# A change to a kernel

A Trainium2 kernel in raw Bass. Each change is traced through the code before it is run; then its result is given, and at the end why.

## The inputs

From the reference program:

~~~python
D_MODEL = 1024
BATCH = 1
SEQ = 1024
DEPTH = 1
CHUNK = 64
Q_BLOCK = 128
HEAD_DIM = 64
N_HEADS_A = 8
N_HEADS_B = 8
IDX_HEADS = 8
IDX_DIM = 64
TOPK_MAX = 256
ROPE_DIM = HEAD_DIM // 4
ROPE_THETA = 500000.0
N_GROUPS = 4
EXPERTS_PER_GROUP = 8
N_EXPERTS = N_GROUPS * EXPERTS_PER_GROUP
TOPK_IN_GROUP = 2
D_EXPERT = 512
EXPERT_BLOCK = 128
RMS_EPS = 1e-6
NEG_INF = -1e30
ATTN_SCALE = HEAD_DIM ** -0.5
IDX_SCALE = IDX_DIM ** -0.5
W_IN_SPLITS = (N_HEADS_A * HEAD_DIM, HEAD_DIM, HEAD_DIM, IDX_HEADS * IDX_DIM, IDX_DIM, IDX_HEADS,
               N_HEADS_B * HEAD_DIM, N_HEADS_B * HEAD_DIM, N_HEADS_B * HEAD_DIM, N_HEADS_B,
               D_MODEL, D_MODEL)
W_IN_COLS = sum(W_IN_SPLITS)
kernel_name = 'hybrid_dsa_fox_hiermoe_adaln_block'
_drawn_inputs = setup_inputs
def setup_inputs(seed: int = 0) -> dict:
    key = jax.random.key(seed)
    ks = jax.random.split(key, 24)
    L, D = DEPTH, D_MODEL
    def nrm(k, shape, scale):
        return jax.random.normal(k, shape, jnp.float32) * scale
    x = nrm(ks[0], (BATCH, SEQ, D), 1.0)
    c = nrm(ks[1], (BATCH, D), 1.0)
    start = jax.random.randint(ks[2], (BATCH, 1), 0, 64, dtype=jnp.int32) * CHUNK
    positions = (start + jnp.arange(SEQ, dtype=jnp.int32)[None, :]).astype(jnp.int32)
    return {
        'x': x,
        'c': c,
        'positions': positions,
        'w_mod': nrm(ks[3], (L, D, 6 * D), D ** -0.5),
        'b_mod': nrm(ks[4], (L, 6 * D), 0.02),
        'g_mix': 1.0 + nrm(ks[5], (L, D), 0.02),
        'w_in': nrm(ks[6], (L, D, W_IN_COLS), D ** -0.5),
        'b_forget': 2.0 + nrm(ks[7], (L, N_HEADS_B), 0.5),
        'w_out_a': nrm(ks[8], (L, N_HEADS_A * HEAD_DIM, D), (N_HEADS_A * HEAD_DIM) ** -0.5),
        'w_out_b': nrm(ks[9], (L, N_HEADS_B * HEAD_DIM, D), (N_HEADS_B * HEAD_DIM) ** -0.5),
        'w_out': nrm(ks[10], (L, D, D), D ** -0.5),
        'g_ffn': 1.0 + nrm(ks[11], (L, D), 0.02),
        'w_group': nrm(ks[12], (L, D, N_GROUPS), D ** -0.5),
        'b_group': nrm(ks[13], (L, N_GROUPS), 0.01),
        'w_router': nrm(ks[14], (L, D, N_EXPERTS), D ** -0.5),
        'b_router': nrm(ks[15], (L, N_EXPERTS), 0.01),
        'w_e_gate': nrm(ks[16], (L, N_EXPERTS, D, D_EXPERT), D ** -0.5),
        'w_e_up': nrm(ks[17], (L, N_EXPERTS, D, D_EXPERT), D ** -0.5),
        'w_e_down': nrm(ks[18], (L, N_EXPERTS, D_EXPERT, D), D_EXPERT ** -0.5),
        'g_final': 1.0 + nrm(ks[19], (D,), 0.02),
    }
def setup_inputs(seed=0):
    import zlib
    import numpy as np
    out = dict(_drawn_inputs(seed))
    spreads = {}
    factors = {'b_group': 6.754, 'b_router': 4.293, 'g_final': 2.839}
    for name, (base, spread) in spreads.items():
        noise = np.random.default_rng([zlib.crc32(name.encode()), seed]).standard_normal(out[name].shape)
        drawn = base * np.exp(spread * noise) if base else spread * noise
        out[name] = __import__('jax').numpy.asarray(drawn.astype(out[name].dtype))
    for name, factor in factors.items():
        out[name] = (out[name] * factor).astype(out[name].dtype)
    return out
~~~

## The kernel

This version passes the check below. Parts that the changes do not touch are left out, as marked.

~~~python
from contextlib import ExitStack
import numpy as np
import concourse.bass as bass
from concourse import mybir
F32 = mybir.dt.float32
F32R = mybir.dt.float32r
BF16 = mybir.dt.bfloat16
F16 = mybir.dt.float16
I32 = mybir.dt.int32
ALU = mybir.AluOpType
ACT = mybir.ActivationFunctionType
AX = mybir.AxisListType
ds = bass.ds
P = 128
D = 1024
S = 1024
KT = D // P
TT = S // P
HD = 64
NH = 8
PAIRS = NH // 2
# ... lines 22 to 27 left out
NE = NG * EPG
FE = 512
NSEL = 2
NT = 2
TB = P // NT
DQ = D // NT
FQ = FE // NT
NX = DQ // P
NH_T = FQ // P
AHEAD = 2 * NT
SETS = 3
BLOCKS = (S * NSEL // TB + NE + AHEAD - 1) // AHEAD * AHEAD
RUN = S // TB
ROWS = BLOCKS + AHEAD
# ... lines 42 to 44 left out
U = 1024
C_QA, C_KA, C_VA, C_QI, C_KI, C_WI = 0, 512, 576, 640, 1152, 1216
C_QB, C_KB, C_VB, C_F, C_GA, C_GB = 1224, 1736, 2248, 2760, 2768, 3792
P_KI, P_WI, P_F, P_KA, P_VA, P_N = 0, 64, 72, 80, 144, 208
W_KA, W_QI, W_KI, W_F, W_N = 0, 128, 640, 712, 720
# ... lines 50 to 54 left out
UNITS = [("b", p, b) for p in range(PAIRS) for b in range(TT - 1, -1, -1)]
UNITS += [("a", p, b) for p in range(PAIRS) for k in range(TT // 2) for b in (TT - 1 - k, k)]
N_B, N_U = PAIRS * TT, 2 * PAIRS * TT
TILES = [b for _, _, b in UNITS[N_B:N_B + TT]]
LEAD = 3
PJ_AT = {0: 0, 1: 1, 2: 2, 3: 3, 5: 4, 7: 5}
SCORE_PAIRS = (TT - TOPK // P) * NH // 2
PIECE_AFTER = [0, 0, 0, 0, 3, 5, 7, 9, 11, 13, 15, 17, 18, 20, 22, 23]
BITS = 31
# ... lines 64 to 69 stand in the diff
GROUP_AT = [0]
TURN_AT = [0]
for _n in range(N_U):
    GROUP_AT.append(GROUP_AT[-1] + len(key_groups(_n)))
    TURN_AT.append(TURN_AT[-1] + len(key_groups(_n)) + (N_B - TT < _n <= N_B))
def qa_turn_at(i):
    return TURN_AT[N_B - TT + 2 + i] - 1
class Tally:
    def __init__(self, sem):
        self.sem, self.n, self.i, self.per, self.n0 = sem, 0, None, 0, 0
    def up(self, ins, by=1):
        ins.then_inc(self.sem, by)
        self.n += by
        return self.now()
    def now(self):
        return self.n if self.i is None else self.i * self.per + self.n
    def enter(self, i, per):
        self.i, self.per, self.n0 = i, per, self.n
    def leave(self, rounds):
        assert self.n - self.n0 == self.per, (self.n - self.n0, self.per)
        self.n = self.n0 + self.per * rounds
        self.i = None
def build(nc, x, c, positions, w_mod, b_mod, g_mix, w_in, b_forget, w_out_a, w_out_b, w_out, g_ffn,
          w_group, b_group, w_router, b_router, w_e_gate, w_e_up, w_e_down, g_final, out):
    w_in_v = w_in[0].rearrange("(t p) n -> p t n", p=P)
# ... lines 95 to 98 left out
    h2_q = h2_d.rearrange("s (q d) -> (s q) d", q=NT)
    y_q = y_d.rearrange("s (q d) -> (s q) d", q=NT)
    cum_d = nc.dram_tensor("cum_rows", (NH, S), F32).ap()
    with ExitStack() as ctx:
# ... lines 103 to 112 left out
        rounded = [sb(f"rounded{u}", [P, U], F32R) for u in range(51)]
        def at(u, n, shape=None):
            a = arena[:, int(u * U):int(u * U) + n]
            if shape is not None:
                names = " ".join(f"a{k}" for k in range(len(shape)))
                a = a.rearrange(f"p ({names}) -> p {names}", **{f"a{k}": s for k, s in enumerate(shape)})
            return a
        ps = ctx.enter_context(nc.psum_tensor("ps", [P, 8, 512], F32))
# ... lines 121 to 140 left out
        hT = at(0, 8 * U, [KT, S])
# ... lines 142 to 179 left out
        wB = [at(u, U, [KT, P]) for u in (15, 13, 41)]
        lg_b = [[at(u, U) for u in s] for s in ((30, 31), (32, 33), (34, 35), (36, 14))]
# ... lines 182 to 188 stand in the diff
        wqa = [at(8 + k / 2, 512) for k in range(6)] + [at(50, 512), at(50.5, 512)]
        atm = [at(41 + z / 2, 512, [NH, HD]) for z in range(2)]
        art = [at(15.5 + z / 4, 256, [2, NH, ROPE]) for z in range(2)]
        qaT = [at(u, 2 * U, [2, S]) for u in (21, 27)]
        bmb = at(8, 4 * U, [4, D])
        gffn = at(12, U)
# ... lines 195 to 207 stand in the diff
        h2 = [at(49 + z, U) for z in range(2)]
        h2T = [at(24 + z, U, [KT, P]) for z in range(2)]
# ... lines 210 to 263 left out
        wo_in = [sem(f"wo_in{z}") for z in range(2)]
        g_ps = sem("g_ps")
        yab_ps = sem("yab_ps")
        g_exp = sem("g_exp")
        mg_done = sem("mg_done")
        wout_in = [sem(f"wout_in{c}") for c in range(4)]
        hhi_ok = sem("hhi_ok")
        hlo_ok = sem("hlo_ok")
        whi_ok = sem("whi_ok")
        wlo_ok = sem("wlo_ok")
# ... lines 274 to 331 left out
        lg_done = sem("lg_done")
        p_done = sem("p_done")
        t_done = sem("t_done")
        pt_copied = sem("pt_copied")
        pv_done = sem("pv_done")
        o_done = sem("o_done")
# ... lines 338 to 350 left out
        dve_chain = sem("dve_chain")
# ... lines 352 to 393 left out
        def _(sp):
# ... lines 395 to 403 left out
            for k in range(2):
                kts = slice(4 * k, 4 * k + 4)
                sp.dma_start(wcat[:, kts, 0:W_F], w_in_v[:, kts, C_KA:C_KA + W_F]).then_inc(wi_in[k], 16)
            sp.dma_start(wcat[:, :, W_F:W_N], w_in_v[:, :, C_F:C_F + NH], allow_slow_non_contiguous=True).then_inc(bmb_in, 16)
            sp.dma_start(wB[0], w_in_v[:, :, C_QB:C_QB + P]).then_inc(wb_in[0], 16)
# ... lines 409 to 414 left out
            for j in range(1, 3):
# ... lines 416 to 419 left out
                sp.dma_start(wB[j], w_in_v[:, :, (C_QB, C_KB, C_VB)[j]:(C_QB, C_KB, C_VB)[j] + P]).then_inc(wb_in[j], 16)
            for kt in range(0, KT, 2):
                sp.dma_start((at(8, 3 * U, [6, 512]) if kt < 6 else at(50, U, [2, 512]))[:, kt % 6:kt % 6 + 2, :],
                             w_in_v[:, kt:kt + 2, C_QA:C_QA + 512]).then_inc(wqa_in, 16)
# ... lines 424 to 429 left out
            def weights_b(p, j):
                col = (C_QB, C_KB, C_VB)[j] + p * P
                sp.dma_start(wB[j], w_in_v[:, :, col:col + P]).then_inc(wb_in[j], 16)
# ... lines 433 to 435 left out
            for p in range(PAIRS - 1):
# ... lines 437 to 439 left out
                if p >= 1:
                    sp.wait_ge(lg_done, 2 * TT * p)
# ... lines 442 to 444 left out
            sp.wait_ge(lg_done, 2 * (N_B + TT))
            sp.wait_ge(qa_ps, TT)
# ... lines 447 to 471 stand in the diff
            sp.dma_start(wgr[:, :, NG:NG + NE], w_router[0].rearrange("(t q) n -> q t n", q=P), allow_slow_non_contiguous=True).then_inc(r_in, 16)
            sp.dma_start(bgr[:, 0:NG], b_group[0:1, :].to_broadcast([P, NG])).then_inc(r_in, 16)
            sp.dma_start(bgr[:, NG:NG + NE], b_router[0:1, :].to_broadcast([P, NE])).then_inc(r_in, 16)
            def weights_gu(c, e):
                for q in range(NT):
                    for j, w in enumerate((w_e_gate, w_e_up)):
                        sp.dma_start(w_gu[c][:, j, q * NX:(q + 1) * NX, :],
                                     w[0, ORDER[e]].rearrange("(q p t) n -> q p t n", q=NT, p=P)[q]).then_inc(wgu_in[c][q], 16)
            def weights_dn(c, e):
# ... lines 481 to 487 stand in the diff
                sp.dma_start(y_d[t * P:(t + 1) * P, :], x1[:, t, :]).then_inc(x1_out, 16)
# ... lines 489 to 519 left out
        def _(pool):
            chain = Tally(pool_chain)
            def link(ins):
                pool.wait_ge(pool_chain, chain.up(ins))
# ... lines 524 to 538 left out
            for t in range(TT):
# ... lines 540 to 542 left out
                for j, col in enumerate((P_KI, P_KA)):
# ... lines 544 to 548 left out
                pool.wait_ge(pool_chain, chain.now())
# ... lines 550 to 554 left out
            for n in range(N_B):
# ... lines 556 to 558 left out
                else:
                    pool.wait_ge(lg_done, 2 * n)
                for z in range(2):
# ... lines 562 to 568 stand in the diff
            chain.up(pool.memset(oneb, 1.0))
            link(pool.memset(later, 1.0))
# ... lines 571 to 574 left out
            chain.up(pool.iota(iq, [[0, NT], [1, TB]], base=0, channel_multiplier=0, allow_small_or_imprecise_dtypes=True))
            chain.up(pool.iota(trash, [[1, 1]], base=S * NT + NT, channel_multiplier=1, allow_small_or_imprecise_dtypes=True))
# ... lines 577 to 581 left out
            def gather(b, q):
                pool.tensor_copy(idx_g[q], table[:, ds(b, 1), 0]).then_inc(idxg_ok, 1)
# ... lines 584 to 586 left out
            def scatter_rows(b, q):
                pool.tensor_copy(idx_s[q], table[:, ds(b, 1), 1:3].rearrange("p o f -> p (o f)")).then_inc(idxs_ok, 1)
# ... lines 589 to 597 left out
            with pool.Fori(0, BLOCKS // AHEAD) as i:
# ... lines 599 to 617 left out
        def _(act):
            act.wait_ge(mrow_ps, 1)
            act.activation(sil, ps[:, 7, 16:16 + KT], ACT.Exp, scale=-1.0).then_inc(silu_e, 1)
# ... lines 621 to 625 left out
            def turned_x(t):
                act.wait_ge(xt_ps, 2 * t + 1)
                act.activation(hT[:, 0:4, t * P:(t + 1) * P], ps[:, 2 * t % 6, :].rearrange("p (j m) -> p j m", j=4), ACT.Copy).then_inc(xt_act, 1)
# ... lines 629 to 637 left out
            for i, bank in enumerate((6, 4)):
                act.wait_ge(mrow_ps, i + 3)
                act.activation(mrow[i][0:1, :], ps[0:1, bank, :], ACT.Copy).then_inc(mrow_ok, 1)
            act.wait_ge(mod1_ok, 2)
            act.wait_ge(xt_dve, TT)
            for kt in (0, 3, 6):
                act.activation(hT[:, kt, :], hT[:, kt, :], ACT.Identity, bias=sh1[:, kt:kt + 1], scale=a1[:, kt:kt + 1]).then_inc(xt_act, 1)
            act.wait_ge(ang_ok, 1)
            act.activation(sin2[:, :, 0, :], angr, ACT.Sin).then_inc(sin_ok, 1)
            act.activation(cos2[:, :, 0, :], angr, ACT.Sin, scale=0.5).then_inc(sin_ok, 1)
            act.wait_ge(consts, 3)
            def project_out(t):
# ... lines 650 to 654 left out
                first, second = ps[:, 2 + t % 2, :], ps[:, t % 2, 0:W_N - 512]
                q_rows = qtm[t % 2].rearrange("p h d -> p (h d)")
                act.activation(kraw[t % 2][:, P_KI:P_KA], second[:, W_KI - 512:W_N - 512], ACT.Copy).then_inc(q_copied, 1)
                act.activation(kraw[t % 2][:, P_KA:P_N], first[:, W_KA:W_QI], ACT.Copy).then_inc(q_copied, 1)
                act.activation(q_rows[:, 0:512 - W_QI], first[:, W_QI:512], ACT.Copy).then_inc(q_copied, 1)
                act.activation(q_rows[:, 512 - W_QI:512], second[:, 0:W_KI - 512], ACT.Copy).then_inc(q_copied, 1)
            def turned_out(t):
                act.wait_ge(it_ps, t + 1)
                act.activation(qiT[:, :, t * P:(t + 1) * P], ps[:, 4 + t % 2, :].rearrange("p (j m) -> p j m", j=4),
                               ACT.Copy).then_inc(it_copied, 1)
                act.activation(kT[:, :, t * P:(t + 1) * P], ps[:, 6 + t % 2, 0:2 * P].rearrange("p (j m) -> p j m", j=2),
                               ACT.Copy).then_inc(it_copied, 1)
# ... lines 667 to 672 left out
            act.activation(fl, fe, ACT.Exp, scale=-1.0).then_inc(f_exp, 1)
            act.wait_ge(f_exp, 1)
            act.activation(fe, fl, ACT.Ln, bias=1.0).then_inc(f_ln, 1)
            def positive(n):
# ... lines 677 to 681 left out
                act.activation(relu[n % 2][:, 0:w], ps[:, b:b + 2, :].rearrange("p a b -> p (a b)")[:, 0:w], ACT.Relu,
                               scale=float(HD ** -0.5)).then_inc(relu_ok, 1)
            def pj_evac(p, g):
                act.wait_ge(pj_ps, 6 * p + g + 1)
                j, half = g // 2, g % 2
                if p == 0 and g == 4:
                    act.wait_ge(acc_ok, 10)
                if j < 2:
                    dst = raw[p % 2][j][:, half * 512:(half + 1) * 512]
                else:
                    dst = vall[p % 2][:, 4 * half:4 * half + 4, :].rearrange("q a n -> q (a n)")
                act.activation(dst, ps[:, 7, :], ACT.Copy, scale=float(HD ** -0.5) if j == 1 else 1.0).then_inc(pj_out, 1)
            def exps(n):
                b = UNITS[n][2]
                for z in range(2):
                    buf, u = logits(n)[z][:, 0:WB[b]], 2 * (n % TT) + z
                    act.wait_ge(lg_done, 2 * n + z + 1)
                    act.activation(buf, buf, ACT.Exp, bias=nmax[:, u:u + 1], scale=-1.0, accum_out=rs[:, u:u + 1]).then_inc(p_done, 1)
            def scaled(n, z):
# ... lines 701 to 703 left out
                act.activation(buf, buf, ACT.Copy, scale=rinv[:, u:u + 1]).then_inc(n_done, 1)
            def turned(n, f):
                g, k, keys = GROUP_AT[n] + f, TURN_AT[n] + f, key_groups(n)[f]
                act.wait_ge(t_done, k + 1)
                if g >= 4:
                    act.wait_ge(pv_done, g - 3)
                act.activation(pT_of(n, g)[:, 0:2 * len(keys) * P], ps[:, 4 + k % 2, 0:2 * len(keys) * P], ACT.Copy).then_inc(pt_copied, 1)
            def qa_copy(i):
                act.wait_ge(qa_ps, i + 1)
                if i >= 2:
                    act.wait_ge(t_done, qa_turn_at(i - 2) + 1)
                act.activation(atm[i % 2].rearrange("p h d -> p (h d)"), ps[:, 7, :], ACT.Copy).then_inc(qa_tm, 1)
            def qa_turned(i):
                k, t = qa_turn_at(i), TILES[i]
                act.wait_ge(t_done, k + 1)
# ... lines 719 to 730 stand in the diff
                    if n == 2 * PIECE_AFTER[4 * g + 3] + 1 + (g > 0):
                        pj_evac(0, g)
            pj_evac(0, 3)
            for n in range(-LEAD, N_U):
                if 1 <= n <= N_B:
                    _, p, b = UNITS[n - 1]
                    act.wait_ge(pv_done, GROUP_AT[n])
                    act.activation(oT[1][p][:, b * P:(b + 1) * P], ps[:, 6, 0:P], ACT.Copy).then_inc(o_done, 1)
                left = [0, 1] if 0 <= n + LEAD - 1 < N_B else []
# ... lines 740 to 746 left out
                if N_B - TT < n <= N_B:
                    qa_turned(n - (N_B - TT) - 1)
                if n + LEAD < N_U:
                    exps(n + LEAD)
                if -3 <= n < -1:
                    pj_evac(0, n + 7)
                elif 0 <= n < N_B - TT and n % TT in PJ_AT:
# ... lines 754 to 781 stand in the diff
                    if t >= 1:
                        act.wait_ge(sq2_ok, t)
# ... lines 784 to 786 left out
                if t >= 1:
                    u = t - 1
                    for h in range(2):
# ... lines 790 to 792 left out
                        act.activation(h2T[u % 2][:, 4 * h:4 * h + 4, :].rearrange("q a n -> q (a n)"), ps[:, 4 + h, :], ACT.Copy).then_inc(h2t_ok, 1)
            act.wait_ge(g_sub, 1)
            act.activation(ex4, ex4, ACT.Exp).then_inc(g_e, 1)
            act.wait_ge(d_sub, 1)
            act.activation(ee, ee, ACT.Exp).then_inc(d_e, 1)
            act.wait_ge(used_ok, 1)
            used = act.value_load(n_used[0:1, :], min_val=1, max_val=BLOCKS)
            def xt_copy(b):
                act.wait_ge(rows_ps, b + 1)
                act.activation(xT.rearrange("q a n -> q (a n)"), ps[:, 0, 0:DQ], ACT.Copy).then_inc(xt_c, 1)
            def gate_exp(b, z):
                act.wait_ge(gu_ps, b + 1)
                act.activation(sg[z], ps[:, 2, 0:FQ], ACT.Exp, scale=-1.0).then_inc(gexp_e, 1)
            def hid_turned(b):
                act.wait_ge(ht_ps, b + 1)
                act.activation(hidT.rearrange("q a n -> q (a n)"), ps[:, 4, 0:FQ], ACT.Copy).then_inc(ht_ok, 1)
            def row_copy(q, n):
                act.wait_ge(xg_in[q], n)
                act.activation(xrow, xg[q], ACT.Copy).then_inc(xg_ok, 1)
# ... lines 812 to 817 left out
            with act.Fori(0, BLOCKS // AHEAD) as i:
# ... lines 819 to 836 left out
        def _(pe):
# ... lines 838 to 904 left out
            def index_scores(n):
# ... lines 906 to 909 left out
                for a in range(0, w, 512):
                    e = min(a + 512, w)
                    for z in range(2):
                        half = slice(z * HD, (z + 1) * HD)
# ... lines 914 to 917 left out
            def piece(g, part):
                j, half = g // 2, g % 2
# ... lines 920 to 945 left out
            def pj_group(p, g):
                j, half = g // 2, g % 2
# ... lines 948 to 961 left out
            def scores(n):
                kind, p, b = UNITS[n]
# ... lines 964 to 967 left out
                else:
                    q, k = qaT[p // 2][:, p % 2, :], kT[:, 1, :]
                    if n < N_B + TT:
                        pe.wait_ge(pt_copied, qa_turn_at(n - N_B) + 1)
                pe.wait_ge(lg_done, 2 * n)
                for a in range(0, WB[b], 512):
                    e = min(a + 512, WB[b])
                    for z in range(2):
                        half = slice(z * HD, (z + 1) * HD)
                        m = pe.matmul(ps[:, 2 * z + a // 512, 0:e - a], q[half, b * P:(b + 1) * P], k[half, a:e], start=True, stop=True)
                m.then_inc(qk_done, 1)
            def turn_p(n, f):
# ... lines 980 to 987 left out
                m.then_inc(t_done, 1)
            def values(n, f):
                kind, p, b = UNITS[n]
                g, k, keys = GROUP_AT[n] + f, TURN_AT[n] + f, key_groups(n)[f]
                pe.wait_ge(pt_copied, k + 1)
                if f == 0:
                    pe.wait_ge(o_done, n)
# ... lines 995 to 1001 left out
                m.then_inc(pv_done, 1)
            pe.wait_ge(relu_ok, N_IU)
            def qa_tile(i):
                t = TILES[i]
                if i == 0:
                    pe.wait_ge(wqa_in, 64)
                    pe.wait_ge(pj_out, 6 * PAIRS)
                else:
                    pe.wait_ge(qa_tm, i)
                for kt in range(KT):
                    m = pe.matmul(ps[:, 7, :], hT[:, kt, t * P:(t + 1) * P], wqa[kt], start=kt == 0, stop=kt == KT - 1)
                m.then_inc(qa_ps, 1)
            def qa_turn(i):
# ... lines 1015 to 1019 left out
                m.then_inc(t_done, 1)
# ... lines 1021 to 1027 left out
            for n in range(-LEAD, N_U):
                if n + LEAD < N_U:
# ... lines 1030 to 1035 left out
                if N_B - TT < n <= N_B:
                    qa_turn(n - (N_B - TT) - 1)
                if -3 <= n < -1:
                    pj_group(0, n + 7)
                elif 0 <= n < N_B - TT and n % TT in PJ_AT:
                    pj_group(n // TT + 1, PJ_AT[n % TT])
                elif N_B - TT <= n < N_B:
                    qa_tile(n - (N_B - TT))
                elif MOD_AT <= n < MOD_AT + 8:
                    modulate(n - MOD_AT)
                if groups:
# ... lines 1047 to 1075 stand in the diff
                    if u >= 1:
                        pe.wait_ge(h2t_ok, 2 * u - 1 + h)
# ... lines 1078 to 1081 left out
            def router_logits(u):
# ... lines 1083 to 1088 left out
                        pe.wait_ge(h2t_ok, 2 * u + kt // 4 + 1)
                    m = pe.matmul(ps[:, 6 + u % 2, 0:NG + NE], h2T[u % 2][:, kt, :], wgr[:, kt, :], start=kt == 0, stop=kt == KT - 1)
# ... lines 1091 to 1105 stand in the diff
                if 1 <= t <= TT:
                    h2_turned(t - 1)
# ... lines 1108 to 1132 left out
            def gate_up(c, chunks):
                for k in chunks:
                    for o in range(NT):
# ... lines 1136 to 1145 left out
            def down(b, c, loaded):
# ... lines 1147 to 1149 left out
                for k in range(FE // P):
                    for o in range(NT):
# ... lines 1152 to 1172 left out
            def expert(e, c, i, before):
                first = 0 if before is None else pe.value_load(run_at[0:1, ds(e, 1)], min_val=1, max_val=BLOCKS)
# ... lines 1175 to 1192 left out
            last = NE - 1
# ... lines 1194 to 1198 left out
        def _(dve):
            chain = Tally(dve_chain)
            def link(ins):
                dve.wait_ge(dve_chain, chain.up(ins))
# ... lines 1203 to 1376 left out
            parts, k, at_cost, at_room = {}, 0, 0, 0
# ... lines 1378 to 1385 left out
            def largest(n):
                kind, p, b = UNITS[n]
                w = WB[b]
                dve.wait_ge(qk_done, n + 1)
                if n >= 4:
                    dve.wait_ge(t_done, TURN_AT[n - 2 if n == N_B + 1 else n - 3])
                for z in range(2):
# ... lines 1393 to 1398 left out
                    dve.tensor_tensor_reduce(logits(n)[z][:, 0:w], ps[:, 2 * z:2 * z + 2, :].rearrange("p a n -> p (a n)")[:, 0:w],
                                             added, -1.0 if kind == "b" else -root, 3e38, ALU.add, ALU.min,
                                             nmax[:, u:u + 1]).then_inc(lg_done, 1)
            def inverse(n):
                u = 2 * (n % TT)
                dve.wait_ge(p_done, 2 * n + 2)
                dve.reciprocal(rinv[:, u:u + 2], rs[:, u:u + 2]).then_inc(r_ok, 1)
# ... lines 1406 to 1411 left out
            def out_a(n):
                _, p, b = UNITS[n]
                dve.wait_ge(pv_done, GROUP_AT[n + 1])
                dve.tensor_copy(oT[0][p][:, b * P:(b + 1) * P], ps[:, 6, 0:P]).then_inc(o_done, 1)
            dve.wait_ge(win_ok, B0)
            def signs_back():
# ... lines 1418 to 1420 left out
                dve.wait_ge(dve_chain, chain.now())
# ... lines 1422 to 1442 left out
            parts[-LEAD] = [count_first, signs_out]
            parts.setdefault(27, []).extend([signs_back, count_above])
            for n, b in CHOOSE_AT.items():
                parts.setdefault(n, []).append(lambda b=b: choose(b - B0))
            def modulate(n):
                if n == 0:
                    dve.wait_ge(bmb_in, 96)
                half = slice((n % 2) * 512, (n % 2 + 1) * 512)
                dve.wait_ge(mbc_ps, n + 1)
                dve.tensor_tensor(acc[2 + n // 2][:, half], ps[:, 7, :], bmb[:, n // 2, half], ALU.add).then_inc(mbc_ok, 1)
# ... lines 1453 to 1470 stand in the diff
                    out_a(n - 1)
                if N_B - TT < n <= N_B:
                    rope_a(n - (N_B - TT) - 1)
                if N_B <= n + LEAD - 1 < N_U:
                    inverse(n + LEAD - 1)
                    scaled(n + LEAD - 1)
                if n + LEAD < N_U:
                    largest(n + LEAD)
                half = len(todo) // 2 if n + LEAD < N_B else 0
                for piece in todo[:half]:
                    piece()
                if n + LEAD < N_B:
                    inverse(n + LEAD)
# ... lines 1484 to 1515 stand in the diff
                dve.tensor_tensor(lgt[:, u, :], ps[:, 6 + u % 2, 0:NG + NE], bgr, ALU.add).then_inc(lg_ok, 1)
            for t in range(TT):
                for n in range(2):
                    cols = slice(n * 512, (n + 1) * 512)
# ... lines 1520 to 1522 left out
                    dve.tensor_tensor(ytmp[t % 2][:, cols], ps[:, 2 * (t % 2) + n, :], gt1[:, cols], ALU.mult).then_inc(yt_ok, 1)
# ... lines 1524 to 1526 left out
                    dve.tensor_tensor(x1[:, t, cols], x1[:, t, cols], ytmp[t % 2][:, cols], ALU.add).then_inc(x1_ok, 1)
# ... lines 1528 to 1530 left out
                link(dve.reciprocal(rstd[:, t:t + 1], rstd[:, t:t + 1]))
# ... lines 1532 to 1534 left out
                halves = (slice(0, 512), slice(512, 1024))
                for h in halves:
                    chain.up(dve.scalar_tensor_tensor(h2[t % 2][:, h], x1[:, t, h], rstd[:, t:t + 1], a2[:, h], ALU.mult, ALU.mult))
                for k, h in enumerate(halves):
                    dve.wait_ge(dve_chain, chain.now() - 1 + k)
# ... lines 1540 to 1553 left out
            for k in range(NT):
                chain.up(dve.memset(part[k * TB:(k + 1) * TB, :], float(k - NT)))
            chain.up(dve.memset(mb[:, :, 0:1], 0.0))
            first_of_max(grp, NG, gmx, key4, i4, oh4)
            dve.tensor_tensor(ex4, grp, gmx.unsqueeze(2).to_broadcast([P, TT, NG]), ALU.subtract).then_inc(g_sub, 1)
# ... lines 1559 to 1565 left out
            dve.tensor_tensor(ee, v2, v1, ALU.subtract).then_inc(d_sub, 1)
# ... lines 1567 to 1569 left out
            dve.wait_ge(dve_chain, chain.now())
# ... lines 1571 to 1605 left out
            for k in range(2):
                half = slice(k * TT, (k + 1) * TT)
# ... lines 1608 to 1637 left out
            high, middle, low = (ps[:, 3, f * ROWS:(f + 1) * ROWS] for f in range(3))
# ... lines 1639 to 1683 left out
def kernel(**inputs):
# ... lines 1685 to 1690 left out
    for name in _INS:
        a = _np.ascontiguousarray(inputs[name])
        arrays[f"in_{name}_dram"] = a
        args.append(nc.dram_tensor(f"in_{name}_dram", a.shape, _mybir.dt.from_np(a.dtype), kind="ExternalInput").ap())
    for i, (shape, dtype) in enumerate(_OUTS):
        dt = _mybir.dt.from_np(_np.dtype(dtype))
        args.append(nc.dram_tensor(f"out_{i}_dram", shape, dt, kind="ExternalOutput").ap())
# ... lines 1698 to 1701 left out
~~~

## The check

Each version is built for the chip and then run in the instruction-level simulator with its race detector on. The run must end, and the outputs must be finite and agree with the reference within bounds. A version can fail by a data race, a semaphore race, a deadlock, NaN or inf, wrong values, a read of memory that it has not written, or a refusal by the build. The simulator fills memory that was never written with NaN and refuses most reads of bytes that still belong to an earlier tile.

## Change 1, to the kernel above

~~~diff
--- before.py
+++ after.py
@@ -64,6 +64,14 @@
 SEARCH_STEPS = range(-1, 27)
 CHOOSE_AT = {28: 7, 29: 6, 30: 5, 31: 2, 32: 4, 33: 3}
 MOD_AT = N_B + TT + 4
+N_G = NT * KT
+SPLIT_AT = {N_B + 14 + j: ("o", j) for j in range(6)}
+SPLIT_AT.update({N_B + 20 + j: ("h", (2, 3, 0, 1)[j]) for j in range(4)})
+SPLIT_AT[N_U - TT + 2] = ("o", 6)
+SPLIT_LAST = {N_U - 3: (4,), N_U - 2: (5, 6), N_U - 1: (7,)}
+O_ORDER = [(1, 0), (1, 1), (1, 2), (1, 3), (0, 0), (0, 1), (0, 2), (0, 3)]
+SPLIT_DONE = 2 * KT
+WOUT_ORDER = (4, 5, 6, 2, 3, 0, 7, 1)
 def key_groups(n):
     b = UNITS[n][2]
     return [range(k, min(k + 2, b + 1)) for k in range(0, b + 1, 2)]
@@ -182,7 +190,8 @@
         lg_a = [[at(u, U) for u in s] for s in ((30, 31), (34, 34.5), (32, 33), (35, 35.5))]
         pT_b = [at(43 + j / 2, 512) for j in range(4)]
         pT_a = [at(u, 512) for u in (36, 36.5, 14, 14.5)]
-        oT = [[at(u, U) for u in (25, 29, 24, 27)], [at(37 + p, U) for p in range(PAIRS)]]
+        o_at = [(25, 15, 24, 27), (37, 38, 39, 40)]
+        oT = [[at(u, U) for u in us] for us in o_at]
         junk = [at(49 + j / 2, 512).bitcast(BF16) for j in range(2)]
         eqt, pre, selt = at(11, U), at(13, U), at(42, U)
         nmax = sm(16)
@@ -195,13 +204,19 @@
         gt1, sh2, a2, gt2 = acc[2:6]
         wO = [[at(8 + 3 * z, U, [KT, P]), at(9 + 3 * z, U, [KT, P]), at(10 + 3 * z, 512, [4, P]), at(10.5 + 3 * z, 512, [4, P])]
               for z in range(2)]
-        eg = [at(34 + z, U) for z in range(2)]
+        eg = [at(49 + z, U) for z in range(2)]
         mT = at(16, 8 * U, [KT, S])
         wout = at(26, 8 * U, [KT, D])
-        h_hi = [rounded[u][:] for u in (41, 42, 43, 44, 49, 50, 15, 36)]
-        h_lo = [rounded[kt][:] for kt in range(KT)]
-        w_hi = [[rounded[30 + 2 * z + g][:] for g in range(2)] for z in range(2)]
-        w_lo = [[rounded[8 + 3 * z + g][:] for g in range(2)] for z in range(2)]
+        def half_tile(u):
+            return rounded[int(u)][:, int(u % 1 * U):int(u % 1 * U) + 512]
+        h_hi = [[half_tile(u) for u in (21.5, 22.5, 23, 23.5, 16.5, 17.5, 18.5, 19.5)],
+                [half_tile(u) for u in (14, 14.5, 36, 36.5, 26, 26.5, 28, 28.5)]]
+        h_lo = [[half_tile(kt + half / 2) for kt in range(KT)] for half in range(2)]
+        o_hi = [[half_tile(41 + 2 * g + kt / 2) for kt in range(4)] for g in range(2)]
+        o_lo = [[[half_tile(o_at[g][kt] + half / 2) for kt in range(4)] for g in range(2)] for half in range(2)]
+        w_hi = [[rounded[30 + 3 * z + g][:] for g in range(3)] for z in range(2)]
+        w_lo = [[rounded[8 + 3 * z + g][:] for g in range(3)] for z in range(2)]
+        w_raw = [[at(8 + 3 * z + g, U) for g in range(3)] for z in range(2)]
         x1 = at(0, 8 * U, [TT, D])
         ytmp = [at(42 + z, U) for z in range(2)]
         sqj = at(44, 512).bitcast(BF16)
@@ -447,25 +462,28 @@
             for q in range(4):
                 sp.dma_start(bmb[:, q, :], b_mod[0:1, (2 + q) * D:(3 + q) * D].to_broadcast([P, D])).then_inc(bmb_in, 16)
             sp.dma_start(gffn, g_ffn[0:1, :].to_broadcast([P, D])).then_inc(bmb_in, 16)
-            def weights_o(m, z):
-                sp.dma_start(wO[z][0], w_in_v[:, :, ds(m * P + C_GA, P)]).then_inc(wo_in[z], 16)
-                sp.dma_start(wO[z][1], w_in_v[:, :, ds(m * P + C_GB, P)]).then_inc(wo_in[z], 16)
-                sp.dma_start(wO[z][2], w_out_a[0].rearrange("(t q) n -> q t n", q=P)[:, :, ds(m * P, P)]).then_inc(wo_in[z], 16)
-                sp.dma_start(wO[z][3], w_out_b[0].rearrange("(t q) n -> q t n", q=P)[:, :, ds(m * P, P)]).then_inc(wo_in[z], 16)
+            def weights_o(u):
+                m, z = u % KT, u % 2
+                cols = slice(m * P, (m + 1) * P)
+                sp.dma_start(wO[z][0], w_in_v[:, :, C_GA + m * P:C_GA + (m + 1) * P]).then_inc(wo_in[z], 16)
+                sp.dma_start(wO[z][1], w_in_v[:, :, C_GB + m * P:C_GB + (m + 1) * P]).then_inc(wo_in[z], 16)
+                sp.dma_start(wO[z][2], w_out_a[0].rearrange("(t q) n -> q t n", q=P)[:, :, cols]).then_inc(wo_in[z], 16)
+                sp.dma_start(wO[z][3], w_out_b[0].rearrange("(t q) n -> q t n", q=P)[:, :, cols]).then_inc(wo_in[z], 16)
             sp.wait_ge(mbc_ok, 9)
-            for z in range(2):
-                weights_o(z, z)
-            with sp.Fori(0, KT // 2 - 1) as i:
-                for z in range(2):
-                    sp.wait_ge(yab_ps, 4 * i + 2 * z + 2)
-                    sp.wait_ge(g_ps, 4 * i + 2 * z + 2)
-                    weights_o(2 * i + 2 + z, z)
-            for k in range(4):
-                if k == 0:
-                    sp.wait_ge(yab_ps, 2 * KT)
-                if k == 2:
-                    sp.wait_ge(g_ps, 2 * KT)
-                sp.dma_start(wout[:, 2 * k:2 * k + 2, :], w_out[0].rearrange("(t q) n -> q t n", q=P)[:, 2 * k:2 * k + 2, :]).then_inc(wout_in[k], 16)
+            for u in range(N_G):
+                if u >= 2:
+                    sp.wait_ge(yab_ps, u - 1)
+                weights_o(u)
+            def weights_out(kts, k):
+                sp.dma_start(wout[:, kts, :], w_out[0].rearrange("(t q) n -> q t n", q=P)[:, kts, :]).then_inc(wout_in[k], 16)
+            sp.wait_ge(yab_ps, N_G - 1)
+            weights_out(slice(4, 7), 0)
+            sp.wait_ge(g_ps, N_G)
+            weights_out(slice(2, 4), 1)
+            weights_out(slice(0, 1), 2)
+            weights_out(slice(7, 8), 2)
+            sp.wait_ge(yab_ps, N_G)
+            weights_out(slice(1, 2), 3)
             for t in range(TT):
                 sp.dma_start(x1[:, t, :], x_v[t]).then_inc(x_in[t], 16)
             sp.dma_start(wgr[:, :, 0:NG], w_group[0].rearrange("(t q) n -> q t n", q=P), allow_slow_non_contiguous=True).then_inc(r_in, 16)
@@ -481,7 +499,6 @@
                 sp.dma_start(w_dn[c].rearrange("p (q t) n -> p q t n", q=NT),
                              w_e_down[0, ORDER[e]:ORDER[e] + 1].rearrange("o (q p t) n -> p (o q) t n", q=NT, p=P)).then_inc(wdn_in[c], 16)
             weights_gu(0, 0)
-            sp.wait_ge(mg_done, 2 * KT + 2)
             weights_dn(0, 0)
             for t in range(TT):
                 sp.wait_ge(x1_ok, 2 * t + 2)
@@ -562,7 +579,7 @@
                     diagonal = bias[p % 2][z][:, b * P:(b + 1) * P]
                     pool.affine_select(out=diagonal, in_=diagonal, compare_op=ALU.is_ge, fill=NEG, base=0,
                                        pattern=[[-1, P]], channel_multiplier=1).then_inc(mask_ok, 1)
-            pool.wait_ge(yab_ps, 2 * KT)
+            pool.wait_ge(yab_ps, N_G)
             pool.wait_ge(x1_ok, 2 * TT)
             pool.wait_ge(sq2_ok, TT)
             chain.up(pool.memset(strict, 1.0))
@@ -719,12 +736,19 @@
                 turned_q = ps[:, 4 + k % 2, :].rearrange("p (j m) -> p j m", j=4)
                 act.activation(qaT[0][:, :, t * P:(t + 1) * P], turned_q[:, 0:2], ACT.Copy).then_inc(qa_half, 1)
                 act.activation(qaT[1][:, :, t * P:(t + 1) * P], turned_q[:, 2:4], ACT.Copy).then_inc(pt_copied, 1)
-            def high(kt):
-                if kt == 0:
+            def high_o(j, half):
+                g, kt = O_ORDER[j]
+                if half == 0:
                     act.wait_ge(lg_done, 2 * (N_B + TT))
-                if kt == KT - 1:
-                    act.wait_ge(pv_done, GROUP_AT[N_U])
-                act.activation(h_hi[kt], hT[:, kt, :], ACT.Copy).then_inc(hhi_ok, 1)
+                    act.wait_ge(o_done, N_B if g == 1 else N_B + (kt + 1) * TT)
+                act.activation(o_hi[g][kt], oT[g][kt][:, half * 512:half * 512 + 512], ACT.Copy).then_inc(hhi_ok, 1)
+            def high(kt, half):
+                if half == 0:
+                    act.wait_ge(lg_done, 2 * (N_B + 2 * TT) if kt < 4 else 2 * N_U)
+                act.activation(h_hi[half][kt], hT[:, kt, half * 512:half * 512 + 512], ACT.Copy).then_inc(hhi_ok, 1)
+            def high_w(u, g):
+                act.wait_ge(wo_in[u % 2], 64 * (u // 2) + 64)
+                act.activation(w_hi[u % 2][g], w_raw[u % 2][g], ACT.Copy).then_inc(whi_ok, 1)
             for n in range(N_IU):
                 positive(n)
                 for g in range(3):
@@ -754,28 +778,35 @@
                     pj_evac(n // TT + 1, PJ_AT[n % TT])
                 elif N_B - TT <= n < N_B:
                     qa_copy(n - (N_B - TT))
-                if n >= N_U - TT and n - (N_U - TT) < KT - 1:
-                    high(n - (N_U - TT))
-            def high_w(slot, n_in):
-                act.wait_ge(wo_in[slot], n_in)
-                for g in range(2):
-                    act.activation(w_hi[slot][g], wO[slot][g].rearrange("q t n -> q (t n)"), ACT.Copy).then_inc(whi_ok, 1)
+                if n in SPLIT_AT:
+                    kind, j = SPLIT_AT[n]
+                    if kind == "o":
+                        high_o(j, 0)
+                    else:
+                        high(j, 0)
+                for kt in SPLIT_LAST.get(n, ()):
+                    high(kt, 0)
+                if n >= N_U - 2:
+                    act.wait_ge(t_done, TURN_AT[N_U - 3])
+                    high_w(0, n - (N_U - 2))
             act.wait_ge(t_done, TURN_AT[N_U])
-            high_w(0, 64)
-            high(KT - 1)
-            def gates(i, more):
-                for z in range(4):
-                    act.wait_ge(g_ps, 4 * i + z + 1)
-                    act.wait_ge(mg_done, 4 * i + z + 1)
-                    act.activation(eg[z % 2], ps[:, 4 * (z % 2):4 * (z % 2) + 2, :].rearrange("q a n -> q (a n)"), ACT.Exp,
-                                   scale=-1.0).then_inc(g_exp, 1)
-                    if z == 0:
-                        high_w(1, 64 * i + 64)
-                    if z == 2 and more:
-                        high_w(0, 64 * i + 128)
-            with act.Fori(0, KT // 2 - 1) as i:
-                gates(i, True)
-            gates(KT // 2 - 1, False)
+            high_o(7, 0)
+            high_w(0, 2)
+            for u in range(N_G):
+                if u == KT:
+                    act.wait_ge(yab_ps, KT)
+                    for j in range(KT):
+                        high_o(j, 1)
+                if u + 1 < N_G:
+                    for g in range(3):
+                        high_w(u + 1, g)
+                if 2 <= u < 6:
+                    for kt in (2 * u - 4, 2 * u - 3):
+                        high(kt, 1)
+                act.wait_ge(g_ps, u + 1)
+                act.wait_ge(mg_done, u + 1)
+                act.activation(eg[u % 2], ps[:, 4 * (u % 2):4 * (u % 2) + 2, :].rearrange("q a n -> q (a n)"), ACT.Exp,
+                               scale=-1.0).then_inc(g_exp, 1)
             for t in range(TT + 1):
                 if t < TT:
                     act.wait_ge(x1_ok, 2 * t + 2)
@@ -1047,29 +1078,31 @@
                     values(n, groups - 1)
             pe.wait_ge(mbc_ok, 9)
             pe.wait_ge(o_done, N_U)
-            with pe.Fori(0, KT // 2) as i:
-                for z in range(4):
-                    slot, half = z // 2, z % 2
-                    w = wO[slot]
-                    if half == 0:
-                        pe.wait_ge(wo_in[slot], 64 * i + 64)
-                    pe.wait_ge(mg_done, 4 * i + z + 1)
-                    tok = slice(half * 512, (half + 1) * 512)
-                    for g in range(2):
-                        for kt in range(4):
-                            m = pe.matmul(ps[:, 4 * half + 2 + g, :], w[2 + g][:, kt, :], oT[g][kt][:, tok], start=kt == 0, stop=kt == 3)
-                    m.then_inc(yab_ps, 1)
-                    if half == 0:
-                        pe.wait_ge(wlo_ok, 4 * i + z + 2)
-                    pe.wait_ge(hlo_ok, KT)
-                    for g in range(2):
-                        for kt in range(KT):
-                            rows = slice(kt * P, (kt + 1) * P)
-                            w_h, h_h = w_hi[slot][g][:, rows], h_hi[kt][:, tok]
-                            for k, (a, b) in enumerate(((w_h, h_h), (w_h, h_lo[kt][:, tok]), (w_lo[slot][g][:, rows], h_h))):
-                                m = pe.matmul(ps[:, 4 * half + g, :], a, b,
-                                              start=kt == 0 and k == 0, stop=kt == KT - 1 and k == 2)
-                    m.then_inc(g_ps, 1)
+            def three_products(out, w_h, w_l, a_h, a_l, first, last):
+                pe.matmul(out, w_h, a_h, start=first, stop=False)
+                pe.matmul(out, w_h, a_l, start=False, stop=False)
+                return pe.matmul(out, w_l, a_h, start=False, stop=last)
+            for half in range(2):
+                with pe.Fori(0, KT // 2) as i:
+                    for slot in range(2):
+                        done = 2 * i + slot + half * KT
+                        pe.wait_ge(mg_done, done + 1)
+                        pe.wait_ge(hlo_ok, SPLIT_DONE * half + (SPLIT_DONE - 1 if half == 0 else KT))
+                        for g in range(2):
+                            pe.wait_ge(wlo_ok, 3 * done + g + 1)
+                            for kt in range(KT):
+                                rows = slice(kt * P, (kt + 1) * P)
+                                m = three_products(ps[:, 4 * slot + g, :], w_hi[slot][g][:, rows], w_lo[slot][g][:, rows],
+                                                   h_hi[half][kt], h_lo[half][kt], kt == 0, kt == KT - 1)
+                        m.then_inc(g_ps, 1)
+                        pe.wait_ge(wlo_ok, 3 * done + 3)
+                        pe.wait_ge(hlo_ok, SPLIT_DONE * (half + 1))
+                        for g in range(2):
+                            for kt in range(4):
+                                rows = slice(g * 512 + kt * P, g * 512 + (kt + 1) * P)
+                                m = three_products(ps[:, 4 * slot + 2 + g, :], w_hi[slot][2][:, rows], w_lo[slot][2][:, rows],
+                                                   o_hi[g][kt], o_lo[half][g][kt], kt == 0, kt == 3)
+                        m.then_inc(yab_ps, 1)
             def h2_turned(u):
                 for h in range(2):
                     pe.wait_ge(h2_ok, 2 * u + h + 1)
@@ -1091,15 +1124,20 @@
                 m.then_inc(lg_ps, 1)
             for t in range(TT + 2):
                 if t < TT:
-                    if t % 4 == 0:
-                        pe.wait_ge(mg_done, 2 * KT + 1 + t // 4)
+                    if t == 0:
+                        pe.wait_ge(g_exp, N_G - 1)
+                        pe.wait_ge(mg_done, 2 + KT)
+                    if t == 1:
+                        pe.wait_ge(mg_done, 2 + N_G - 1)
+                    if t == 4:
+                        pe.wait_ge(mg_done, 2 + N_G)
                     for n in range(2):
                         if t >= 2:
                             pe.wait_ge(yt_ok, 2 * (t - 2) + n + 1)
-                        for kt in range(KT):
-                            if t == 0 and n == 0 and kt % 2 == 0:
-                                pe.wait_ge(wout_in[kt // 2], 16)
-                            m = pe.matmul(ps[:, 2 * (t % 2) + n, :], mT[:, kt, t * P:(t + 1) * P], wout[:, kt, n * 512:(n + 1) * 512], start=kt == 0, stop=kt == KT - 1)
+                        for k, kt in enumerate(WOUT_ORDER):
+                            if t == 0 and n == 0 and k in (0, 3, 5, 7):
+                                pe.wait_ge(wout_in[(0, 3, 5, 7).index(k)], 32 if k == 5 else 16)
+                            m = pe.matmul(ps[:, 2 * (t % 2) + n, :], mT[:, kt, t * P:(t + 1) * P], wout[:, kt, n * 512:(n + 1) * 512], start=k == 0, stop=k == KT - 1)
                         m.then_inc(y_ps, 1)
                 if t == TT:
                     router_logits(TT - 2)
@@ -1453,18 +1491,26 @@
             def modulate_a2():
                 dve.wait_ge(mbc_ok, 8)
                 dve.scalar_tensor_tensor(a2, a2, 1.0, gffn, ALU.add, ALU.mult).then_inc(mbc_ok, 1)
-            def low(kt):
-                dve.wait_ge(hhi_ok, kt + 1)
-                dve.tensor_tensor(h_lo[kt], hT[:, kt, :], h_hi[kt].bitcast(F32), ALU.subtract).then_inc(hlo_ok, 1)
-            def low_w(slot, n):
-                for g in range(2):
-                    dve.wait_ge(whi_ok, n + g + 1)
-                    dve.tensor_tensor(w_lo[slot][g], wO[slot][g].rearrange("q t n -> q (t n)"), w_hi[slot][g].bitcast(F32), ALU.subtract).then_inc(wlo_ok, 1)
+            split = Tally(hlo_ok)
+            def low_o(j, half):
+                g, kt = O_ORDER[j]
+                dve.wait_ge(hhi_ok, split.n + 1)
+                split.up(dve.tensor_tensor(o_lo[half][g][kt], oT[g][kt][:, half * 512:half * 512 + 512], o_hi[g][kt].bitcast(F32), ALU.subtract))
+            def low(kt, half):
+                dve.wait_ge(hhi_ok, split.n + 1)
+                split.up(dve.tensor_tensor(h_lo[half][kt], hT[:, kt, half * 512:half * 512 + 512], h_hi[half][kt].bitcast(F32), ALU.subtract))
+            def low_w(u, g):
+                dve.wait_ge(whi_ok, 3 * u + g + 1)
+                dve.tensor_tensor(w_lo[u % 2][g], w_raw[u % 2][g], w_hi[u % 2][g].bitcast(F32), ALU.subtract).then_inc(wlo_ok, 1)
             for n in range(MOD_AT, MOD_AT + 8):
                 parts.setdefault(n, []).append(lambda n=n: modulate(n - MOD_AT))
             parts[MOD_AT + 7].append(modulate_a2)
-            for n in range(N_U - TT + 1, N_U):
-                parts.setdefault(n, []).append(lambda n=n: low(n - (N_U - TT) - 1))
+            for n, (kind, j) in SPLIT_AT.items():
+                parts.setdefault(n + 1, []).append(lambda kind=kind, j=j: low_o(j, 0) if kind == "o" else low(j, 0))
+            for n in range(N_U - 2, N_U):
+                for kt in SPLIT_LAST[n - 1]:
+                    parts.setdefault(n, []).append(lambda kt=kt: low(kt, 0))
+            parts.setdefault(N_U - 1, []).append(lambda: low_w(0, 0))
             for n in range(-LEAD, N_U):
                 todo = parts.get(n, [])
                 if n > N_B:
@@ -1484,32 +1530,32 @@
                 for piece in todo[half:]:
                     piece()
             out_a(N_U - 1)
-            low_w(0, 0)
-            low(KT - 1)
+            low(KT - 1, 0)
+            low_w(0, 1)
+            low_o(KT - 1, 0)
+            low_w(0, 2)
             dve.wait_ge(dve_chain, chain.now())
             dve.sem_inc(mg_done, 2)
-            def merge(i, more):
-                for z in range(4):
-                    dve.wait_ge(g_exp, 4 * i + z + 1)
-                    e = eg[z % 2]
-                    link(dve.tensor_scalar(e, e, 1.0, None, ALU.add))
-                    link(dve.reciprocal(e, e))
-                    dve.wait_ge(yab_ps, 4 * i + z + 1)
-                    for g in range(2):
-                        chain.up(dve.tensor_tensor(e[:, g * 512:(g + 1) * 512], e[:, g * 512:(g + 1) * 512],
-                                                   ps[:, 4 * (z % 2) + 2 + g, :], ALU.mult))
-                    dve.wait_ge(dve_chain, chain.now())
-                    dve.tensor_tensor(mT[:, ds(2 * i + z // 2, 1), (z % 2) * 512:(z % 2 + 1) * 512].rearrange("q a n -> q (a n)"),
-                                      e[:, 0:512], e[:, 512:1024], ALU.add).then_inc(mg_done, 1)
-                    if z == 0:
-                        low_w(1, 4 * i + 2)
-                    if z == 2 and more:
-                        low_w(0, 4 * i + 4)
-            with dve.Fori(0, KT // 2 - 1) as i:
-                chain.enter(i, 4 * 4)
-                merge(i, True)
-                chain.leave(KT // 2 - 1)
-            merge(KT // 2 - 1, False)
+            for u in range(N_G):
+                if u == KT:
+                    for j in range(KT):
+                        low_o(j, 1)
+                if u + 1 < N_G:
+                    for g in range(3):
+                        low_w(u + 1, g)
+                if 2 <= u < 6:
+                    for kt in (2 * u - 4, 2 * u - 3):
+                        low(kt, 1)
+                e = eg[u % 2]
+                dve.wait_ge(g_exp, u + 1)
+                link(dve.tensor_scalar(e, e, 1.0, None, ALU.add))
+                link(dve.reciprocal(e, e))
+                dve.wait_ge(yab_ps, u + 1)
+                for g in range(2):
+                    chain.up(dve.tensor_tensor(e[:, g * 512:(g + 1) * 512], e[:, g * 512:(g + 1) * 512],
+                                               ps[:, 4 * (u % 2) + 2 + g, :], ALU.mult))
+                dve.wait_ge(dve_chain, chain.now())
+                dve.tensor_tensor(mT[:, u % KT, u // KT * 512:u // KT * 512 + 512], e[:, 0:512], e[:, 512:1024], ALU.add).then_inc(mg_done, 1)
             dve.wait_ge(r_in, 64)
             def route_in(u):
                 dve.wait_ge(lg_ps, u + 1)
~~~

### Trace

1. Hunks in order.
- Constants: N_G=16, SPLIT_AT, SPLIT_LAST, O_ORDER, SPLIT_DONE=16, WOUT_ORDER. N_B=32, N_U=64, TT=8.
- `oT[0][1]` moves from unit 29 to 15.
- Buffers: `eg` moves to 49/50; `h_hi` and `h_lo` become half tiles; `o_hi` (41 to 44.5), `o_lo` (in place on oT), three `w_hi` (30–32, 33–35), `w_lo` and `w_raw` (8–10, 11–13).
- SP: `weights_o(u)` for 16 rounds, `wout` in four parts, and the `mg_done` wait before `weights_dn` goes.
- Pool: waits `yab_ps` 16, numerically unchanged.
- ACT: `high_o`, `high`, `high_w`, unrolled exp loop.
- PE: token half outermost, three products for both gates and values, new waits in the output projection.
- DVE: `low_o`, `low`, `low_w`, unrolled merge.

2. Do the ACT and DVE split orders match? ACT: n=46..51 gives o0..o5, n=52..55 gives h2,3,0,1, n=58 gives o6, n=61 h4, n=62 h5,h6, n=63 h7, then o7. DVE places each SPLIT_AT item at n+1, h4 at 62, h5,h6 at 63, then `low(KT - 1, 0)` and `low_o(KT - 1, 0)`. The order is the same and `hhi_ok >= split.n + 1` runs 1..16. The lambdas bind their arguments as defaults, and `half` is 0 for those n, so the order survives. After h7 the count is 15, which is PE's `SPLIT_DONE - 1`; o7 makes 16.

3. Second half: `high(kt, 1)` at u=2..5 gives 17..24, then eight `high_o(j, 1)` at u=8 give 25..32. PE waits `16 + KT` = 24 before the gates and 32 before the values. Both engines put these in the same rounds, so the counts name the right tiles.

4. Are `oT` inputs complete? `high_o` for g=0 waits `N_B + (kt + 1) * TT`: o4 at n=50 needs 40, made by `out_a(39)` in DVE trip 40; o6 at n=58 needs 56, made in trip 56; o7 needs 64, made by `out_a(63)` ahead of the final lows. For g=1, `o_done >= 32` implies the last B values are finished, so `pT_b` at 43..44.5 is free. `selt` at 42 is used by choose, last at n=33; o6 comes at 58. `atm` at 41 ends by n=32; o4 comes at 50.

5. Unit 15 for `oT[0][1]`: its printed tenants are `wB[0]` and `art` (15.5, 15.75). `qa_turn(7)` and `rope_a` end at n=32. The first write there is `out_a(40)`, behind `pv_done` GROUP_AT[41], later on PE's queue; the Trainium skill's TensorE page says MATMULs complete in program order. Clear among printed names.

6. `h_hi[0]`: 21.5 and 22.5 are the upper halves of `qaT[0]` for pairs 0 and 1, read by units 32..47. `lg_done >= 2 * (N_B + 2 * TT)` means `largest(47)` is done, hence its scores. Units 16.5..19.5 wait `2 * N_U`; `largest(63)` is in DVE trip 60 while ACT asks at 61, so no cycle. The older tenants of 23 and 16–20 stand in lines left out.

7. Does `mT` (16..23) overwrite `h_hi[0]` too soon? For u<8 merge writes first halves. Only 23.0 collides, as `mT[7]` at u=7; `h_hi[0][2]` is last read by gates of unit 7, and merge 7 waits `g_exp` 8, which follows `g_ps` 8. Second halves begin at u=8 with 16.5, after unit 8's `g_ps`. No overlap in time.

8. `high_w(0, 0)` at n=62 writes unit 30 while attention still runs. Four sets of `lg_a` with large and small units alternating suggest 30/31 for n%4=0; the definition of `logits` is left out. Under that map, unit 60 is the last user, and `t_done >= TURN_AT[61]` covers units through 60. Unit 31 is written at 63, and 32 (unit 62's) only after TURN_AT[64]. The design is consistent.

9. In round u, ACT writes `w_hi[(u+1)%2][2]`, read by unit u-1's values; ACT itself has only waited `g_ps` u. Is that a race? `high_w` waits `wo_in` for weights u+1, and SP issues those after `yab_ps >= u`, which is unit u-1's values. The load itself replaces `w_raw`/`w_lo` under the same wait. For u=1 SP waits `yab_ps` 1 before `weights_o(2)`. Closed through the DMA. Each slot has one set of four in flight, so 64·k means all landed.

10. `h_hi[1]`: 14, 14.5, 36, 36.5 are `pT_a`; 28 is `qaT[1]` pair 3. They are written from u=2, after ACT waited `g_ps` 2, which follows all attention on PE. `o_hi` is reused at u=8 behind `yab_ps` 8.

11. Cycles: PE unit d waits `mg_done >= d + 1`, with 2 seeded, so merge d-2. ACT round u waits `mg_done >= u + 1`, merge u-2, which also frees `eg[u % 2]`. DVE round u performs `low_w(u + 1)` first, needing `yab_ps` u, unit u-1, which needs merge u-3. At u=8 ACT waits unit 7, which needs merge 5. At u=15 no further weights are asked for. No cycle.

12. PSUM: unit u uses banks 4(u%2)..+3. Gate groups have banks 4·slot+g and values 4·slot+2+g, each with `start` on its first product, so groups never share a bank. Reuse by u+2 waits merge u.

13. Output projection: t=0 uses banks 0,1, last read by exp 14, covered by `g_exp` 15; `mg_done` 10 means the first-half `mT` is complete. t=1 uses banks 2,3, read by merge 14, covered by 17. t=4 needs all merges, 18. `wout` parts: 4,5,6 (units 30–32) after `yab_ps` 15, slot 0's last use; 28,29,26,33 after `g_ps` 16; 27 (`oT[0][3]`) after `yab_ps` 16. PE's waits at k=0,3,5,7 match the parts, with 32 for the two-DMA part.

14. Removed `mg_done` wait before `weights_dn(0, 0)`: it protected memory still used by merges. Merges now use only 49/50 and `mT`; 49/50 hold `h2` next, so a weight buffer preloaded there would already clash. `w_hi`, `h_hi[1]` and `oT` are dead at `yab_ps` 16. `w_dn`'s address is left out.

15. Operands: moving [128, 512], stationary [128, 128], both F32R, one bank of output. `w_raw[z][2]` joins `wO[2]` and `wO[3]`, so `g*512 + kt*P` addresses the right weight. DVE subtracts with one dtype view, in place element for element, all in SBUF. High-high, high-low and low-high products keep values close to the direct fp32 ones.

16. Forecast: no fault was found. The riskiest new access is ACT's rewrite of `w_hi[slot][2]` while values of the previous user may run; `act.wait_ge(wo_in[u % 2], ...)` behind SP's `sp.wait_ge(yab_ps, u - 1)` closes it. The remaining risk is in tenants of units defined in omitted lines.

Verdict before the run: it passes the check (chance of passing: 80 in 100).

### Result

The version passed the check. It also gave the right result on a Trainium2 chip.

## Why change 1 passed

A near version failed with a data race:

~~~text
PsumBankConflict: PSUM bank conflict (core 0): PE WRITE(ps) and the earlier Activation READ(ps) both use PSUM bank 0, partitions 0-31, and nothing orders them: the earlier instruction is Activation instruction #657 and engine PE is only synchronized with Activation instructions through #656.
Prior Instruction I-2920 : ACT Activation wait:S[mg_done]>=15 out=[dt.float32@arena_set+50176:[[52224, 128], [1, 1024]]] in=[dt.float32@ps_set:[[4096, 128], [1, 1024]], 0, -1, 0] func=ActivationFunctionType.Exp  update:S[g_exp]++1
[cut]
~~~

From that version to this one:

~~~diff
--- before.py
+++ after.py
@@ -1125,6 +1125,11 @@
             for t in range(TT + 2):
                 if t < TT:
-                    if t % 4 == 0:
-                        pe.wait_ge(mg_done, 2 + KT + t // 4 * KT)
+                    if t == 0:
+                        pe.wait_ge(g_exp, N_G - 1)
+                        pe.wait_ge(mg_done, 2 + KT)
+                    if t == 1:
+                        pe.wait_ge(mg_done, 2 + N_G - 1)
+                    if t == 4:
+                        pe.wait_ge(mg_done, 2 + N_G)
                     for n in range(2):
                         if t >= 2:
~~~

The weakest place is the start of the output projection. Tile t=0 writes `ps[:, 2 * (t % 2) + n, :]`, banks 0 and 1, while ACT's exponential of unit 14 still reads `4 * (u % 2)` onward, also banks 0 and 1. The near version waited at t=0 only for `2 + KT` = 10 on `mg_done`: two seeds and merges 0..7, enough for the first-half `mT` but ordering no later exponential.

The message names an ACT Exp with `S[mg_done]>=15`; `u + 1` = 15 gives u=14, and its output offset 50176 is `eg[0]`. PE was synchronized only through instruction #656, not #657.

Here `pe.wait_ge(g_exp, N_G - 1)` needs 15, so exponentials 0..14 are done. Banks 2 and 3, read by merge 14, are covered at t=1 by `2 + N_G - 1` = 17; the near version lacked that too, but its message shows only the ACT pair. The old kernel waited for `2 * KT + 1` = 17 at t=0.

The rule is the Trainium skill's PSUM page: two engines on one bank and quadrant must be ordered by a semaphore. The message agrees.

The trace in hindsight. The forecast was right. Step 13 decided it: it matched `g_exp` 15 to exponential 14 on banks 0,1 and 17 to merge 14 on banks 2,3, which is the fault of the near version. Step 16 named another access as riskiest. Step 8 rested on a guessed map of `logits`, step 14 on the unprinted address of `w_dn`, and step 6 left older tenants of units 16–20 and 23 open; step 10 did not trace unit 26. The passing run settles these for the simulator, and the correct chip run supports them there.

To carry over. When a loop's wait is lowered so that the next phase starts early, list each PSUM bank that phase writes first and check that the wait counts the last reader of that bank on every engine, not only the producer of its input.
